# A change to a kernel

A Trainium2 kernel in Tile. Each change is traced through the code before it is run; then its result is given, and at the end why.

## The inputs

From the reference program:

~~~python
D_MODEL = 1024
BATCH = 1
SEQ = 512
DEPTH = 1
SSD_INNER = D_MODEL
SSD_HEAD_DIM = 64
SSD_HEADS = SSD_INNER // SSD_HEAD_DIM
SSD_GROUPS = 4
SSD_STATE = 128
SSD_CHUNK = 128
SSD_CONV = 4
SSD_BC = SSD_GROUPS * SSD_STATE
SSD_CONV_CH = SSD_INNER + 2 * SSD_BC
DT_MIN = 0.001
DT_MAX = 0.1
ATT_HEAD_DIM = 64
ATT_HEADS = D_MODEL // 128
ATT_INNER = ATT_HEADS * ATT_HEAD_DIM
Q_BLOCK = 128
N_GROUPS = 4
EXPERTS_PER_GROUP = 4
N_EXPERTS = N_GROUPS * EXPERTS_PER_GROUP
TOP_K = 2
EXPERT_FF = D_MODEL // 2
IN_SIZES = (SSD_INNER, SSD_CONV_CH, SSD_HEADS, ATT_INNER, ATT_INNER, ATT_INNER, ATT_HEADS, D_MODEL, D_MODEL)
N_IN = sum(IN_SIZES)
N_MOD = 6
DEEPNORM_ALPHA = (2 * DEPTH) ** 0.25
DEEPNORM_BETA = (8 * DEPTH) ** -0.25
LN_EPS = 1e-5
kernel_name = 'hybrid_ssd_fox_hmoe_deepnorm_adaln'
~~~

The reference program's inputs, by name, type and shape:

~~~text
x: float32 [1, 512, 1024]
c: float32 [1, 1024]
w_mod: float32 [1, 1024, 6144]
b_mod: float32 [1, 6144]
w_in: float32 [1, 1024, 6680]
conv_w: float32 [1, 4, 2048]
conv_b: float32 [1, 2048]
dt_bias: float32 [1, 16]
a_log: float32 [1, 16]
d_skip: float32 [1, 16]
ssd_norm_w: float32 [1, 1024]
forget_b: float32 [1, 8]
w_ssd_o: float32 [1, 1024, 1024]
w_att_o: float32 [1, 512, 1024]
w_o: float32 [1, 1024, 1024]
ln1_g: float32 [1, 1024]
ln1_b: float32 [1, 1024]
w_router_group: float32 [1, 1024, 4]
b_router_group: float32 [1, 4]
w_router_expert: float32 [1, 1024, 16]
b_router_expert: float32 [1, 16]
w_gate: float32 [1, 16, 1024, 512]
w_up: float32 [1, 16, 1024, 512]
w_down: float32 [1, 16, 512, 1024]
ln2_g: float32 [1, 1024]
ln2_b: float32 [1, 1024]
~~~

## The kernel

This version passes the check below. Parts that the changes do not touch are left out, as marked.

~~~python
from contextlib import ExitStack, contextmanager
import concourse.bass as bass
import concourse.tile as tile
from concourse import mybir
from concourse.bass import ds
from concourse.masks import make_identity
from concourse._compat import with_exitstack
F32 = mybir.dt.float32
F32R = mybir.dt.float32r
BF16 = mybir.dt.bfloat16
I32 = mybir.dt.int32
AF = mybir.ActivationFunctionType
ALU = mybir.AluOpType
AX = mybir.AxisListType
P = 128
S = 512
D = 1024
NT = S // P
KT = D // P
FF = 512
NE = 16
ALPHA = 2.0 ** 0.25
EPS = 1e-5
NEG = -1.0e30
BIG = 32768.0
UNIT = 512
EVAC = 400
DUE = 8, 4, 4
H = P // 2
INL = 3
MAXO = 10
class Chunk:
    def __init__(self, mem, tl, u0, n):
        self.mem, self.tl, self.u0, self.n = mem, tl, u0, n
        self.ap = mem.tiles[tl][:, u0 * UNIT:(u0 + n) * UNIT]
    def v(self, *dims):
        n = 1
        for d in dims:
            n *= d
        a = self.ap[:, :n]
        if len(dims) == 1:
            return a
        if len(dims) == 2:
            return a.rearrange("p (a b) -> p a b", b=dims[1])
        return a.rearrange("p (a b c) -> p a b c", b=dims[1], c=dims[2])
    def free(self):
        self.mem.free(self)
class Mem:
    def __init__(self, pool, name, n_units, dtype, per_tile=4, tags=()):
        self.tiles, self.state, self.clock, self.name, self.kept, self.packed = [], [], 0, name, 0, False
        while n_units > 0:
            n = min(per_tile, n_units)
            kw = dict(tag=tags[len(self.tiles)], bufs=1) if len(self.tiles) < len(tags) else {}
            self.tiles.append(pool.tile([P, n * UNIT], dtype, name=f"{name}{len(self.tiles)}", **kw))
            self.state.append([0] * n)
            n_units -= n
    def room(self, n, reserve=0):
        if sum(x is not None for st in self.state for x in st) < n + reserve:
            return False
        return any(None not in st[u:u + n] for st in self.state for u in range(0, len(st) - n + 1, n))
    def alloc(self, n):
        best = None
        for t, st in enumerate(self.state):
            for u in range(0, len(st) - n + 1, n):
                run = st[u:u + n]
                if None in run:
                    continue
                key = (n < 4 and t < self.kept, self.packed and None not in st, max(run), t, u)
                if best is None or key < best:
                    best = key
        if best is None:
            raise RuntimeError(f"{self.name}: no room for {n} units: {self.state}")
        t, u = best[-2:]
        for i in range(u, u + n):
            self.state[t][i] = None
        return Chunk(self, t, u, n)
    def free(self, ch):
        self.clock += 1
        for i in range(ch.u0, ch.u0 + ch.n):
            assert self.state[ch.tl][i] is None
            self.state[ch.tl][i] = self.clock
class Banks:
    def __init__(self, tiles):
        self.tiles, self.i = tiles, 0
    def get(self):
        self.i += 1
        return self.tiles[(self.i - 1) % len(self.tiles)]
@with_exitstack
def hybrid_layer(ctx: ExitStack, tc: tile.TileContext, A, out):
    nc = tc.nc
    cp = ctx.enter_context(tc.tile_pool(name="cp", bufs=1))
    psp = ctx.enter_context(tc.tile_pool(name="psp", bufs=1, space=bass.MemoryType.PSUM))
    banks = [psp.tile([P, 512], F32, name=f"bank{i}") for i in range(8)]
# ... lines 94 to 96 left out
    FM = Mem(cp, "fm", 52, F32)
    RM = Mem(cp, "rm", 48, F32R, tags=[f"both{n}" for n in range(12)])
# ... lines 99 to 104 left out
    def row_bcast(src, n, off=0):
        return bass.AP(tensor=src.tensor, offset=src.offset + off, ap=[[0, P], [1, n]])
# ... lines 107 to 121 left out
    def load_wdf():
        nc.sync.dma_start(wdf[:, :, 0:16], w_in_k[:, :, 3072:3088])
        nc.sync.dma_start(wdf[:, :, 16:24], w_in_k[:, :, 4624:4632])
    w_mod_k = w_mod.rearrange("(k p) n -> p k n", p=P)
    def mod_load(c0):
        raw = FM.alloc(4)
        nc.sync.dma_start(raw.v(KT, 256), w_mod_k[:, :, c0:c0 + 256])
        return raw
    def mod_pair(j, kh):
        raw = FM.alloc(4)
        for t, c0 in enumerate((D, 0)):
            nc.sync.dma_start(raw.v(4, 512)[:, :, t * 256:(t + 1) * 256],
                              w_mod_k[:, 4 * kh:4 * kh + 4, c0 + j * 256:c0 + (j + 1) * 256])
        return raw
    mod0 = [mod_pair(0, kh) for kh in range(2)]
    ident = cp.tile([P, P], F32, name="ident")
    make_identity(nc, ident)
    itf = cp.tile([P, P], F32, name="itf")
    nc.gpsimd.iota(itf, pattern=[[1, P]], base=0, channel_multiplier=0, allow_small_or_imprecise_dtypes=True)
    pcol = cp.tile([P, 1], F32, name="pcol")
    nc.gpsimd.iota(pcol, pattern=[[1, 1]], base=0, channel_multiplier=1, allow_small_or_imprecise_dtypes=True)
    tri = cp.tile([P, P], F32, name="tri")
    nc.vector.tensor_scalar(tri, itf, pcol, None, op0=ALU.is_ge)
    negm = cp.tile([P, P], F32, name="negm")
    nc.vector.tensor_scalar(negm, itf, pcol, NEG, op0=ALU.is_gt, op1=ALU.mult)
    ones = cp.tile([P, P], F32, name="ones")
    nc.vector.memset(ones, 1.0)
    epsc = cp.tile([P, 1], F32, name="epsc")
    nc.vector.memset(epsc, EPS)
    bias24 = cp.tile([P, 24], F32, name="bias24")
    nc.gpsimd.dma_start(bias24[:, 0:16], row_bcast(A["dt_bias"], 16))
    nc.gpsimd.dma_start(bias24[:, 16:24], row_bcast(A["forget_b"], 8))
    nega = cp.tile([P, 16], F32, name="nega")
    nc.gpsimd.dma_start(nega, row_bcast(A["a_log"], 16))
    dsr = cp.tile([P, 16], F32, name="dsr")
    nc.gpsimd.dma_start(dsr, row_bcast(A["d_skip"], 16))
    dsk = cp.tile([P, 8], F32, name="dsk")
# ... lines 159 to 161 left out
    cols = cp.tile([P, 112], F32, name="cols")
    colp = tr.get()
    nc.tensor.transpose(colp[:, 0:8], rc, ident[0:8, 0:8])
    nc.vector.tensor_copy(cols[:, 0:8], colp[:, 0:8])
    ctan = cp.tile([P, KT], F32, name="ctan")
    nc.scalar.activation(ctan, cols[:, 0:8], AF.Tanh, scale=0.5)
    cact = cp.tile([P, KT], F32, name="cact")
    nc.vector.scalar_tensor_tensor(cact, ctan, 1.0, cols[:, 0:8], op0=ALU.add, op1=ALU.mult)
    nc.vector.tensor_scalar(cact, cact, 0.5, None, op0=ALU.mult)
    colp = tr.get()
    nc.tensor.transpose(colp[:, 0:104], rw, ident[0:104, 0:104])
    nc.vector.tensor_copy(cols[:, 8:24], colp[:, 0:16])
    nc.vector.tensor_scalar(cols[:, 24:112], colp[:, 16:104], 0.5, None, op0=ALU.mult)
    rwc.free()
    def ln_stats(src, name):
        st = cp.tile([P, 2, 6], F32, name=f"st_{name}")
        mv = cp.tile([P, 4], F32, name=f"mv_{name}")
        for hf in range(2):
            nc.vector.bn_stats(st[:, hf, :], src[:, hf * 512:(hf + 1) * 512])
        nc.vector.bn_aggr(mv[:, 0:2], st)
        nc.scalar.activation(mv[:, 2:3], mv[:, 1:2], AF.Sqrt, bias=epsc)
        nc.vector.reciprocal(mv[:, 2:3], mv[:, 2:3])
        return mv
# ... lines 185 to 189 left out
    def split(hi, lo, src):
        ins = nc.scalar.copy(hi, src)
        nc.vector.tensor_tensor(lo, src, hi.bitcast(F32), op=ALU.subtract)
        return ins
    class Stream:
        def __init__(self):
            self.raws, self.parts, self.raw_of = [], [], {}
            self.nload = self.nsplit = self.ntake = 0
            self.load_ahead, self.split_ahead = 3, 2
        def add(self, units, loads, parts):
            for n, part in enumerate(parts):
                self.parts.append((len(self.raws), n == len(parts) - 1) + part)
            self.raws.append((units, loads))
        def load(self, upto, must):
            while self.nload < len(self.raws) and self.nload <= upto:
                units, loads = self.raws[self.nload]
                if self.nload > must and not FM.room(units):
                    return
                raw = FM.alloc(units)
                loads(raw)
                self.raw_of[self.nload] = raw
                self.nload += 1
        def pump(self):
            pos = self.ntake
            while True:
                if self.nsplit < len(self.parts):
                    at = self.parts[self.nsplit][0]
                    self.load(at + self.load_ahead, at if self.nsplit <= pos else -1)
                if self.nsplit >= len(self.parts) or self.nsplit > pos + self.split_ahead:
                    return
                r, last, units, view, shape = self.parts[self.nsplit]
                if r >= self.nload or (self.nsplit > pos and not RM.room(2 * units)):
                    return
                hi = RM.alloc(units)
                if self.nsplit > pos and not RM.room(units):
                    hi.free()
                    return
                lo = RM.alloc(units)
                hv, lv = hi.v(*shape), lo.v(*shape)
                with tc.issue_after(normed.ins):
                    split(hv, lv, view(self.raw_of[r]))
                if last:
# ... lines 232 to 234 left out
        def take(self):
            self.pump()
            self.ntake += 1
            r = self.parts[self.ntake - 1][1:]
            self.parts[self.ntake - 1] = (self.parts[self.ntake - 1][0],)
            return r
# ... lines 241 to 244 left out
        def loads(raw):
            r = raw.v(k_tiles, n * P)
            j = 0
            while j < n:
                m = 1
                while j + m < n and offs[j + m] == offs[j] + m * P:
                    m += 1
                ws.issued = nc.sync.dma_start(r[:, :, j * P:(j + m) * P], wk[:, :, offs[j]:offs[j] + m * P])
                j += m
        def view(j):
            return lambda raw: raw.v(k_tiles, n * P)[:, :, j * P:(j + 1) * P]
        u = k_tiles * P // UNIT
        ws.add(u * n, loads, [(u, view(j), (k_tiles, P)) for j in range(n)])
    def rows_of(w, k0, nk):
        return w.rearrange("(k p) n -> p k n", p=P)[:, k0:k0 + nk, :]
    def add_rows(w, k0, nk, n):
        def loads(raw):
            nc.sync.dma_start(raw.v(nk, n), rows_of(w, k0, nk))
        def view(t):
            return lambda raw: raw.v(2, D)[:, t, :]
        ws.add(4, loads, [(2, view(t), (D,)) for t in range(2)])
# ... lines 266 to 282 left out
    class Experts:
        def __init__(self, experts, raws):
            self.src = []
            for wg_, wu_, wd_ in experts:
                self.src += [(rows_of(w, k0, 4), 4, FF) for k0 in (0, 4) for w in (wg_, wu_)]
                self.src += [(rows_of(wd_, k0, 2), 2, D) for k0 in (0, 2)]
            self.raws, self.nload, self.ndrop = raws, 0, 0
        def load(self):
            while self.nload < len(self.src) and self.nload < self.ndrop + len(self.raws):
                src, nk, n = self.src[self.nload]
                nc.sync.dma_start(self.piece(self.nload).rearrange("p (a b) -> p a b", b=n), src)
                self.nload += 1
        def piece(self, n):
            return self.raws[n % len(self.raws)]
        def up(self, e, k):
            assert self.nload >= 6 * e + 4
            return [self.piece(6 * e + 2 * (k // 4) + n)[:, k % 4 * FF:(k % 4 + 1) * FF] for n in range(2)]
        def down(self, e, k):
            assert self.nload >= 6 * e + 6
            return [self.piece(6 * e + 4 + k // 2)[:, k % 2 * D + n * 512:k % 2 * D + (n + 1) * 512]
                    for n in range(2)]
        def drop(self, n):
            self.ndrop += n
            self.load()
    ew = Experts([(wg_all[e], wu_all[e], wd_all[e]) for e in range(NE)], [])
    modc = cp.tile([P, 16], F32, name="modc")
    def mod_sum(raws, accs):
        for k in range(KT):
            for raw, acc in zip(raws, accs):
                r = raw.v(KT, 256)[:, k, :]
                if k == 0:
                    nc.vector.tensor_scalar(acc, r, cact[:, 0:1], None, op0=ALU.mult)
                else:
                    nc.vector.scalar_tensor_tensor(acc, r, cact[:, k:k + 1], acc, op0=ALU.mult, op1=ALU.add)
        for raw in raws:
            raw.free()
    def mm3(pt, whi, wlo, act, nk, ks=None):
        for k in ks if ks is not None else range(nk):
            ah, al = act[k]
            nc.tensor.matmul(pt, whi[:, k, :], ah.ap, start=(k == 0), stop=False)
            nc.tensor.matmul(pt, whi[:, k, :], al.ap, start=False, stop=False)
            nc.tensor.matmul(pt, wlo[:, k, :], ah.ap, start=False, stop=(k == nk - 1))
    acc6 = banks[0:3] + banks[5:8]
    hT = []
    for j in range(4):
# ... lines 328 to 338 left out
        for t in range(4):
            nc.tensor.matmul(pt[:, t:t + 1], acc.ap[:, t * P:(t + 1) * P], ones[:, 0:1], start=True, stop=True)
        acc.free()
        for t, sc_ in enumerate((1, 0)):
            o = 8 * sc_ + 2 * j
            nc.vector.scalar_tensor_tensor(modc[:, o:o + 2], pt[:, 2 * t:2 * t + 2], float(sc_),
                                           cols[:, 8 + o:10 + o], op0=ALU.add, op1=ALU.add)
        if j == 3:
            load_wdf()
        ws.load(j, -1)
        for k in (2 * j, 2 * j + 1):
            pt = tr.get()
            for i in range(NT):
                nc.tensor.transpose(pt[:, i * P:(i + 1) * P], xts[i].v(D)[:, k * P:(k + 1) * P], ident)
            hi, lo, full = RM.alloc(1), RM.alloc(1), FM.alloc(1)
            nc.scalar.activation(hi.ap, pt, AF.Identity, bias=modc[:, k:k + 1], scale=modc[:, 8 + k:9 + k])
# ... lines 355 to 368 left out
    def proj(act, nk):
        hi, lo, hv, lv = ws.take()
        pt = mm.get()
        mm3(pt, hv, lv, act, nk)
        hi.free()
        lo.free()
        return pt
    hp = ExitStack()
    hp.enter_context(tc.high_priority(100000))
    wdrc = RM.alloc(1)
    wdr = wdrc.v(KT, 48)
# ... lines 380 to 382 left out
    i2 = cp.tile([48, 24], F32, name="i2")
    nc.vector.tensor_tensor(i2, ident[0:48, 0:24], ident[0:48, 24:48], op=ALU.add)
    pt = tr.get()
    for k in range(KT):
# ... lines 387 to 393 left out
    for c in range(NT):
        nc.tensor.matmul(dfp[:, c, :], dfT.ap[0:48, c * P:(c + 1) * P], i2, start=True, stop=True)
    dfT.free()
    smc, r64c = FM.alloc(2), FM.alloc(1)
    sm = {nm: smc.v(10, NT, 24)[:, n] for n, nm in
          enumerate(("pre", "npre", "u", "s", "s2", "pl", "sp", "a24", "tot", "dtoe"))}
    nc.vector.tensor_tensor(sm["pre"], dfp, bias24[:, None, :].to_broadcast([P, NT, 24]), op=ALU.add)
    nc.vector.tensor_scalar(sm["pre"][:, :, 16:24], sm["pre"][:, :, 16:24], -1.0, None, op0=ALU.mult)
# ... lines 402 to 419 left out
    a24f = sm["a24"].rearrange("p c n -> p (c n)")
    nc.tensor.matmul(pt[:, 0:96], tri, a24f, start=True, stop=True)
    nc.tensor.matmul(pt[:, 96:192], ones, a24f, start=True, stop=True)
    cs = pt[:, 0:96].rearrange("p (c n) -> p c n", n=24)
    nc.vector.tensor_copy(sm["tot"].rearrange("p c n -> p (c n)"), pt[:, 96:192])
    r64 = r64c.v(NT, 24)
    nc.vector.tensor_copy(r64, cs)
    fo = cp.tile([P, 8], F32, name="fo")
# ... lines 428 to 440 left out
    for c in range(NT):
        nc.tensor.transpose(pt[0:24, c * P:(c + 1) * P], r64[:, c, :], ident)
    rowsC = FM.alloc(1)
    nc.scalar.copy(rowsC.ap[0:24], pt[0:24])
    nc.gpsimd.dma_start(rowd, rowsC.ap[0:24])
    rowsC.free()
    def row_of(h):
        r = FM.alloc(1)
        nc.gpsimd.dma_start(r.ap, bass.AP(tensor=rowd.tensor, offset=rowd.offset + h * S, ap=[[0, P], [1, S]]))
        return r
    sums_of = {h: row_of(h) for h in range(2)}
    hp.close()
    def conv(pt, j):
        a = FM.alloc(1)
        t = FM.alloc(1)
        with tc.high_priority(EVAC):
            nc.scalar.copy(t.ap, pt)
            nc.scalar.activation(a.ap, pt, AF.Identity, bias=cols[:, 88 + j:89 + j], scale=cols[:, 72 + j:73 + j])
# ... lines 459 to 472 left out
    def proj_in():
        return ready.pop(0) if ready else proj(hT, KT)
    for g in range(4):
# ... lines 476 to 481 left out
        for t in range(2):
            pt = proj_in()
            th, z = FM.alloc(1), FM.alloc(1)
            with tc.high_priority(EVAC):
                nc.scalar.activation(th.ap, pt, AF.Tanh, scale=0.5)
                nc.scalar.copy(z.ap, pt)
# ... lines 488 to 491 left out
        for c in range(NT):
            nc.tensor.matmul(pt[:, c * P:(c + 1) * P], Bc.ap[:, c * P:(c + 1) * P], Cc.ap[:, c * P:(c + 1) * P],
                             start=True, stop=True)
        cbm = FM.alloc(1)
        nc.vector.tensor_tensor(cbm.v(NT, P), pt.rearrange("p (c l) -> p c l", l=P),
                                tri[:, None, :].to_broadcast([P, NT, P]), op=ALU.mult)
        pt = tr.get()
        for c in range(3):
            nc.tensor.transpose(pt[:, c * P:(c + 1) * P], Bc.ap[:, c * P:(c + 1) * P], ident)
        Bt = FM.alloc(1)
        nc.scalar.copy(Bt.ap[:, 0:384], pt[:, 0:384])
# ... lines 503 to 507 left out
        for c2 in range(2):
            pt = tr.get()
            for c in (2 * c2, 2 * c2 + 1):
                for t in range(2):
                    o = (c % 2) * 256 + t * P
                    nc.tensor.transpose(pt[:, o:o + P], xs[t].ap[:, c * P:(c + 1) * P], ident)
            pv = pt.rearrange("p (c h d) -> p c h d", c=2, h=4)
            hsl = slice(4 * g, 4 * g + 4)
# ... lines 516 to 524 left out
        for c in range(3):
            nc.tensor.matmul(pts[c // 2][:, (c % 2) * 256:(c % 2) * 256 + 256], Bt.ap[:, c * P:(c + 1) * P],
                             xde.v(4, 256)[:, c, :], start=True, stop=True)
        Bt.free()
        xde.free()
# ... lines 530 to 536 left out
        for t in range(2):
            j = 2 * g + t
            Ms = []
            E = FM.alloc(1)
            for h in range(2 * j + 2, 2 * j + 4):
                sums_of[h] = row_of(h)
            for hh in range(2):
                h = 2 * j + hh
                M = sums_of.pop(h)
# ... lines 546 to 554 left out
            for c in range(1, NT):
                nc.tensor.matmul(po[:, c * P:(c + 1) * P], sv[:, c - 1, t * P:(t + 1) * P],
                                 Cc.ap[:, c * P:(c + 1) * P], start=True, stop=True)
            nc.vector.tensor_tensor(E.ap[:, P:], po[:, P:], E.ap[:, P:], op=ALU.mult)
            py = sc.get()
            for c in range(NT):
                for hh in range(2):
                    nc.tensor.matmul(py[hh * 64:(hh + 1) * 64, c * P:(c + 1) * P], xdv[:, c, 2 * t + hh, :],
                                     Ms[hh].ap[:, c * P:(c + 1) * P], start=True, stop=True)
            y = FM.alloc(1)
            nc.vector.scalar_tensor_tensor(y.ap, xs[t].ap, dsk[:, j:j + 1], py, op0=ALU.mult, op1=ALU.add)
# ... lines 566 to 585 left out
    pt = tr.get()
    nc.tensor.matmul(pt, ones, ssq.ap, start=True, stop=True)
    nc.scalar.activation(ssq.ap, pt, AF.Sqrt, bias=epsc, scale=1.0 / (4.0 * D))
    nc.vector.reciprocal(ssq.ap, ssq.ap)
# ... lines 590 to 602 left out
    for j in range(4):
# ... lines 604 to 608 left out
        for c in range(NT):
            nc.tensor.transpose(pt[:, c * P:(c + 1) * P], vv.ap[:, c * P:(c + 1) * P], ident)
        vt = FM.alloc(1)
        nc.scalar.copy(vt.ap, pt)
        vv.free()
        po = banks[2]
        mxs = cp.tile([P, 2, NT, 2], F32, name=f"mxs{j}")
# ... lines 616 to 625 left out
        for i in range(NT):
            w = (i + 1) * P
            pss = [sc.get(), sc.get()]
            for (hh, hs), ps in zip(heads, pss):
                nc.tensor.matmul(ps[:, 0:w], q.ap[hs, i * P:(i + 1) * P], kk.ap[hs, 0:w], start=True, stop=True)
            PTs = []
            for (hh, hs), ps in zip(heads, pss):
                L = FM.alloc(1)
# ... lines 634 to 640 left out
                sm_ = mxs[:, hh, i, 1:2]
                nc.vector.tensor_reduce(mx, L.ap[:, 0:w], axis=AX.X, op=ALU.max, negate=True)
                nc.scalar.activation(L.ap[:, 0:w], L.ap[:, 0:w], AF.Exp, bias=mx, accum_out=sm_)
                nc.vector.reciprocal(sm_, sm_)
                nc.vector.tensor_scalar(L.ap[:, 0:w], L.ap[:, 0:w], sm_, None, op0=ALU.mult)
                pp = tr.get()
                for c in range(i + 1):
                    nc.tensor.transpose(pp[:, c * P:(c + 1) * P], L.ap[:, c * P:(c + 1) * P], ident)
                L.free()
                PT = FM.alloc(1)
# ... lines 651 to 670 left out
    br = cp.tile([P, 20], F32, name="br")
    wr = cp.tile([P, KT, 20], F32, name="wr")
    with tc.issue_after(ws.issued.ins):
        nc.sync.dma_start(wr[:, :, 0:4], A["w_router_group"][0].rearrange("(k p) n -> p k n", p=P))
        nc.sync.dma_start(wr[:, :, 4:20], A["w_router_expert"][0].rearrange("(k p) n -> p k n", p=P))
# ... lines 676 to 679 left out
    def mod_row(idx, plus, row, col=None):
        def piece(j):
# ... lines 682 to 687 left out
            pt = tr.get()
            nc.tensor.matmul(pt[:, 0:256], ones, a, start=True, stop=True)
            if col is not None:
                for t in range(2):
                    nc.tensor.matmul(pt[:, 256 + t:257 + t], a[:, t * P:(t + 1) * P], ones[:, 0:1],
                                     start=True, stop=True)
                nc.vector.tensor_scalar(col[:, 2 * j:2 * j + 2], pt[:, 256:258], plus, None, op0=ALU.add)
            nc.vector.tensor_scalar(row[:, j * 256:(j + 1) * 256], pt[:, 0:256], plus, None, op0=ALU.add)
# ... lines 696 to 699 left out
    col2 = cp.tile([P, 2, KT], F32, name="col2")
# ... lines 701 to 704 left out
    def some(due):
        while todo and len(todo) > 16 - due:
            todo.pop(0)()
# ... lines 708 to 754 left out
    def rtile(nm, shape, dt=F32):
        if dt is I32:
            return cp.tile(shape, dt, name=f"rt_{nm}")
        n = 1
        for d in shape[1:]:
            n *= d
        w = n if dt is F32 else -(-n // 2)
        a = rtc[0][:, rtc[1]:rtc[1] + w]
        if dt is not F32:
            a = a.bitcast(dt)[:, 0:n]
        rtc[1] += -(-w // 2) * 2
        for ax_ in range(len(shape) - 1, 1, -1):
            a = a.rearrange("p (a b) -> p a b", b=shape[ax_]) if ax_ == len(shape) - 1 else \
                a.rearrange("p (a b) c -> p a b c", b=shape[ax_])
        return a
# ... lines 770 to 776 left out
    half = rtile("half", [P, 1])
    nc.vector.tensor_scalar(half, pcol, float(H), None, op0=ALU.is_ge)
    nc.vector.tensor_scalar(itb[:, 0:H], itf[:, 0:H], 1.0, None, op0=ALU.add)
    nc.vector.tensor_copy(itb[:, H:P], itb[:, 0:H])
    itbs = [itb] + [rtile(f"itb{t}", [P, P], BF16) for t in range(1, INL)]
    for t in range(1, INL):
        nc.vector.tensor_scalar(itbs[t], itb, float(t * H), None, op0=ALU.add)
    aux = rtile("aux", [P, NT, NE, 5], BF16)
    pcol2 = rtile("pcol2", [P, 1])
    nc.vector.tensor_scalar(pcol2, pcol, 2.0, None, op0=ALU.mult)
    nc.vector.tensor_copy(aux[:, :, :, 0], pcol2.unsqueeze(2).to_broadcast([P, NT, 16]))
    for c in range(NT):
        nc.vector.memset(aux[:, c, :, 1], float(2 * c * P) - BIG)
    bigb = rtile("bigb", [P, 5], BF16)
    nc.vector.memset(bigb, 0.0)
# ... lines 792 to 802 left out
    for _ in range(3):
        ew.raws.append(FM.alloc(4).ap)
    ew.load()
    lgg, lge = rtile("lgg", [P, NT, 4]), rtile("lge", [P, NT, 16])
    gm, m1c, m2c, tmx = (rtile(n, [P, NT]) for n in ("gm", "m1c", "m2c", "tmx"))
# ... lines 808 to 815 left out
        def over(a, m):
            return a[:, sl].unsqueeze(2).to_broadcast([P, n, m])
        def first_max(mx, src, t, m):
            nc.vector.tensor_reduce(mx[:, sl], src, axis=AX.X, op=ALU.max)
            if n == 1:
                nc.vector.scalar_tensor_tensor(t[:, sl], src, mx[:, sl], rev[:, None, 0:m], op0=ALU.is_equal,
                                               op1=ALU.mult)
            else:
                nc.vector.tensor_tensor(t[:, sl], src, over(mx, m), op=ALU.is_equal)
                nc.vector.tensor_tensor(t[:, sl], t[:, sl], rev[:, None, 0:m].to_broadcast([P, n, m]), op=ALU.mult)
            nc.vector.tensor_reduce(tmx[:, sl], t[:, sl], axis=AX.X, op=ALU.max)
# ... lines 827 to 846 left out
    def ranks(sl):
        for i in range(sl.start, sl.stop):
            pr = brk[:, i * 20:(i + 1) * 20]
            for c in range(i):
                nc.tensor.matmul(pr, onesb, selb[:, c, :], start=(c == 0), stop=False)
            nc.tensor.matmul(pr, trisb, selb[:, i, :], start=(i == 0), stop=True)
        pr = brk[:, 20 * sl.start:20 * sl.stop].rearrange("p (c n) -> p c n", n=20)
        nc.vector.scalar_tensor_tensor(rk[:, sl], pr,
                                       1.0, selb[:, sl], op0=ALU.add, op1=ALU.mult)
    @contextmanager
    def in_order(engines):
        traced = nc.cur_bb.bb.instructions
        n, prev = len(traced), {}
        yield
        for ins in traced[n:]:
            if ins.engine in engines:
                if ins.engine in prev:
                    tc.add_manual_dep(ins, prev[ins.engine], mybir.DependencyInfo(
                        mybir.DependencyClass.NoSync, mybir.DependencyReason.DATA), reason="in_order")
                prev[ins.engine] = ins.name
    h2s, h2Ts, wps = [None] * NT, [None] * NT, [None] * NT
    def w_o(i):
        wps[i] = [mm2.get(), mm2.get()]
        tsl = slice(i * P, (i + 1) * P)
        for halves in ((0,), (1,)) if i == NT - 1 else ((0, 1),):
            for k in range(KT):
                mh, ml = mg[k]
                wh, wl = wo[k][0:2]
                for sta, mov in ((mh, wh), (mh, wl), (ml, wh)):
                    for hf in halves:
                        nc.tensor.matmul(wps[i][hf], sta.ap[:, tsl], mov.ap[:, hf * 512:(hf + 1) * 512],
                                         start=(k == 0 and sta is mh and mov is wh),
                                         stop=(k == KT - 1 and sta is ml))
    def norms(i):
        r, mv = xrs[i], cp.tile([P, 8], F32, name=f"mv_{i}")
        h2s[i] = FM.alloc(2)
        h2, junk = h2s[i].v(D), jk.v(D)
        for hf in range(2):
            hs = slice(hf * 512, (hf + 1) * 512)
            nc.vector.tensor_tensor(h2[:, hs], wps[i][hf], gt1[:, hs], op=ALU.mult)
        nc.vector.scalar_tensor_tensor(r, r, ALPHA, h2, op0=ALU.mult, op1=ALU.add, accum_out=mv[:, 0:1])
        for n, (dst, gain, bias, acc) in enumerate(((r, ln1g, ln1b, mv[:, 4:5]), (h2, sc2, sh2, None))):
            m_, v_ = mv[:, 4 * n + 1:4 * n + 2], mv[:, 4 * n + 2:4 * n + 3]
            nc.vector.tensor_scalar(m_, mv[:, 4 * n:4 * n + 1], -1.0 / D, None, op0=ALU.mult)
# ... lines 891 to 893 left out
            nc.vector.reciprocal(v_, v_)
            if acc is not None:
                nc.vector.scalar_tensor_tensor(dst, h2, v_, bias, op0=ALU.mult, op1=ALU.add, accum_out=acc)
            else:
                nc.vector.scalar_tensor_tensor(dst, h2, v_, bias, op0=ALU.mult, op1=ALU.add)
        nc.gpsimd.dma_start(h2d[i * P:(i + 1) * P, :], h2)
    def transposed(i):
        h2Ts[i] = FM.alloc(2)
        h2T, h2 = h2Ts[i].v(D), h2s[i].v(D)
        for hf in range(2):
            pt = tr.get()
            for k in range(4):
                nc.tensor.transpose(pt[:, k * P:(k + 1) * P], h2[:, (4 * hf + k) * P:(4 * hf + k + 1) * P], ident)
            nc.scalar.copy(h2T[:, hf * 512:(hf + 1) * 512], pt)
        h2s[i].free()
    def logits(i):
        h2T = h2Ts[i].v(D)
        for k in range(KT):
            nc.tensor.matmul(blg[:, i * 20:(i + 1) * 20], h2T[:, k * P:(k + 1) * P], wr[:, k, :],
                             start=(k == 0), stop=(k == KT - 1))
        h2Ts[i].free()
    def keep_x1(i):
        r = xrs[i]
        nc.scalar.mul(r, r, ALPHA)
        nc.gpsimd.dma_start(moed[i * P:(i + 1) * P, :], r)
    ET = mybir.EngineType
    i3, h3 = NT - 1, [slice(hf * 512, (hf + 1) * 512) for hf in range(2)]
    st3 = cp.tile([P, 2, 6], F32, name="st3")
    mv3 = cp.tile([P, 4], F32, name="mv3")
    t3, h23 = [], []
    def stat3():
        nc.vector.bn_aggr(mv3[:, 0:2], st3)
        nc.scalar.activation(mv3[:, 2:3], mv3[:, 1:2], AF.Sqrt, bias=epsc)
        nc.vector.reciprocal(mv3[:, 2:3], mv3[:, 2:3])
    def last_sum():
        t, r = t3[0].v(D), xrs[i3]
        for hf, hs in enumerate(h3):
            nc.vector.tensor_tensor(t[:, hs], wps[i3][hf], gt1[:, hs], op=ALU.mult)
            nc.vector.scalar_tensor_tensor(r[:, hs], r[:, hs], ALPHA, t[:, hs], op0=ALU.mult, op1=ALU.add)
            nc.vector.bn_stats(st3[:, hf, :], r[:, hs])
        stat3()
    def last_norms():
        t, r = t3[0].v(D), xrs[i3]
        for hf, hs in enumerate(h3):
            nc.vector.scalar_tensor_tensor(r[:, hs], r[:, hs], mv3[:, 0:1], ln1g[:, hs], op0=ALU.subtract, op1=ALU.mult)
            nc.vector.scalar_tensor_tensor(r[:, hs], r[:, hs], mv3[:, 2:3], ln1b[:, hs], op0=ALU.mult, op1=ALU.add)
            nc.vector.bn_stats(st3[:, hf, :], r[:, hs])
        stat3()
        nc.vector.scalar_tensor_tensor(mv3[:, 3:4], mv3[:, 0:1], -1.0, mv3[:, 2:3], op0=ALU.mult, op1=ALU.mult)
        for hf, hs in enumerate(h3):
            nc.scalar.activation(t[:, hs], r[:, hs], AF.Identity, bias=mv3[:, 3:4], scale=mv3[:, 2:3])
    def last_h2():
        h23.append(FM.alloc(2))
        h2, h2T = h23[0].v(D), h2Ts[i3].v(D)
        for hf, hs in enumerate(h3):
            pt = tr.get()
            for k in range(4 * hf, 4 * hf + 4):
                nc.tensor.transpose(pt[:, k % 4 * P:(k % 4 + 1) * P], h2T[:, k * P:(k + 1) * P], ident)
            nc.scalar.copy(h2[:, hs], pt)
            nc.scalar.dma_start(h2d[i3 * P:(i3 + 1) * P, hs], h2[:, hs])
    def last_logits():
        t = t3[0].v(D)
        h2Ts[i3] = FM.alloc(2)
        h2T = h2Ts[i3].v(D)
        for hf in range(2):
            pt = tr.get()
            for k in range(4 * hf, 4 * hf + 4):
                nc.tensor.transpose(pt[:, k % 4 * P:(k % 4 + 1) * P], t[:, k * P:(k + 1) * P], ident)
            for k in range(4 * hf, 4 * hf + 4):
                nc.scalar.activation(h2T[:, k * P:(k + 1) * P], pt[:, k % 4 * P:(k % 4 + 1) * P], AF.Identity,
                                     bias=col2[:, 1, k:k + 1], scale=col2[:, 0, k:k + 1])
        for k in range(KT):
            nc.tensor.matmul(blg3[:, 0:20], h2T[:, k * P:(k + 1) * P], wr[:, k, :], start=(k == 0), stop=(k == KT - 1))
    bgu, bys, bhid, bix = (banks[0], banks[1], banks[1]), [banks[2], banks[6]], banks[5], banks[7]
    h2d2 = h2d.rearrange("s (h d) -> (s h) d", h=2)
    moed2 = moed.rearrange("s (h d) -> (s h) d", h=2)
    xgs, xTs, sgs, yos, ohs = {}, {}, [], [], []
    hidT = []
    kinds = (0, 0), (0, 1), (1, 0), (1, 1), (0, 2)
    def clear_early(BM):
        for et in kinds:
            xgs[et] = BM.alloc(1).ap
        sgs.extend(BM.alloc(1).ap for _ in range(2))
        for a in (*xgs.values(), *sgs):
            nc.gpsimd.memset(a, 0.0)
    def setup_experts():
        for c_ in (gt1c, sc2c, sh2c):
            c_.free()
        FM.packed = True
        for et in kinds:
            xTs[et] = FM.alloc(1).ap
        xgs[1, 2], xTs[1, 2] = xgs[0, 2], xTs[0, 2]
        yos.extend(FM.alloc(1).ap for _ in range(2))
        hidT.append(FM.alloc(1).v(4, H))
# ... lines 988 to 990 left out
        while FM.room(4):
            ew.raws.append(FM.alloc(4).ap)
        ew.raws.append(xrc[1].ap)
        ew.load()
    ixs = [[rtile(f"ix{e}{t}", [P, 1], I32) for t in range(INL)] for e in range(3)]
    gws = [[rtile(f"gw{e}{t}", [P, 1]) for t in range(INL)] for e in range(3)]
    ixl = [rtile(f"ixl{e}", [P, 1], I32) for e in range(2)]
    gwl = [rtile(f"gwl{e}", [P, 1]) for e in range(2)]
    rkx = rtile("rkx", [P, NT])
    def onehots(oh, ranks, slots):
        for c in range(NT):
            nc.vector.tensor_scalar(oh[:, c, :], slots, ranks[:, c:c + 1], None, op0=ALU.is_equal)
    def tokens(oh, au, ix, gw, xg, n0=0, n1=5, at=128):
        pi = bix[:, at + n0:at + n1]
        nc.tensor.matmul(pi, onesb, bigb[:, n0:n1], start=True, stop=False)
        for c in range(NT):
            nc.tensor.matmul(pi, oh[:, c, :], au(c)[:, n0:n1], start=False, stop=(c == NT - 1))
        if n0 == 0:
            nc.vector.tensor_scalar(ix, bix[:, at:at + 1], bix[:, at + 1:at + 2], half, op0=ALU.add, op1=ALU.add)
            nc.gpsimd.indirect_dma_start(out=xg, out_offset=None, in_=h2d2,
                                         in_offset=bass.IndirectOffsetOnAxis(ap=ix[:, 0:1], axis=0),
                                         bounds_check=2 * S - 1, oob_is_err=False)
        if n1 == 5:
            nc.vector.tensor_reduce(gw, bix[:, at + 2:at + 5], axis=AX.X, op=ALU.add)
    def oh_of(e, t):
        return ohs[t if e or t == 2 else 3 + t]
    def tile_ranks(e, t):
        onehots(oh_of(e, t), rk[:, :, e], itbs[t])
    def tile_tokens(e, t, n0=0, n1=5):
        tokens(oh_of(e, t), lambda c: aux[:, c, e, :], ixs[e % 3][t], gws[e % 3][t], xgs[e % 2, t], n0, n1,
               128 + 8 * (e % 2 * 3 + t))
    def x_columns(xg, xT):
        pt = tr.get()
        for b in range(4):
            nc.tensor.transpose(pt[:, b * P:(b + 1) * P], xg[:, b * P:(b + 1) * P], ident)
        nc.scalar.copy(xT, pt)
    def gates_of_all():
        ge = rtile("ge", [P, NT, 4])
        nc.vector.tensor_tensor(ge, lgg, gm.unsqueeze(2).to_broadcast([P, NT, 4]), op=ALU.subtract)
        nc.scalar.activation(ge, ge, AF.Exp)
        gp, ew, p1, p2 = (rtile(n, [P, NT]) for n in ("gp", "ew", "p1", "p2"))
        nc.vector.tensor_tensor(ew, m2c, m1c, op=ALU.subtract)
        nc.scalar.activation(ew, ew, AF.Exp)
        nc.vector.tensor_tensor(oh2, selb[:, :, 0:16], oh1, op=ALU.subtract)
        nc.vector.tensor_reduce(gp, ge, axis=AX.X, op=ALU.add)
        nc.vector.scalar_tensor_tensor(p1, ew, 1.0, gp, op0=ALU.add, op1=ALU.mult)
        nc.vector.reciprocal(p1, p1)
        nc.vector.tensor_tensor(p2, p1, ew, op=ALU.mult)
        nc.vector.tensor_tensor(oh1, oh1, p1.unsqueeze(2).to_broadcast([P, NT, 16]), op=ALU.mult)
        nc.vector.tensor_tensor(oh2, oh2, p2.unsqueeze(2).to_broadcast([P, NT, 16]), op=ALU.mult)
        gates = rtile("gates", [P, NT, 16])
        nc.vector.tensor_tensor(gates, oh1, oh2, op=ALU.add)
        for t in range(3):
            nc.vector.tensor_copy(aux[:, :, :, 2 + t], gates)
            if t < 2:
                nc.vector.tensor_tensor(gates, gates, aux[:, :, :, 2 + t], op=ALU.subtract)
    NB = S // H - INL
    cnt = rtile("cnt", [P, 16])
    cnti = rtile("cnti", [P, 17], I32)
    ext = rtile("ext", [P, NB, 16])
    nov = rtile("nov", [P, 1])
    pc = banks[1][:, 0:20]
    def counts(c0, c1):
        for c in range(c0, c1):
            nc.tensor.matmul(pc, onesb, selb[:, c, :], start=(c == 0), stop=(c == NT - 1))
    def over_counts():
        nc.vector.tensor_copy(cnt, pc[:, 0:16])
        nc.vector.tensor_copy(cnti[:, 0:16], cnt)
        for b in range(NB):
            nc.vector.tensor_scalar(ext[:, b, :], cnt, float((b + INL) * H) + 0.5, None, op0=ALU.is_gt)
        nc.vector.tensor_reduce(nov, ext, axis=AX.XY, op=ALU.add)
        nc.vector.tensor_copy(cnti[:, 16:17], nov)
    jk = FM.alloc(2)
    t3.append(FM.alloc(2))
    first3, last1 = slice(0, NT - 1), slice(NT - 1, NT)
    with in_order((ET.PE, ET.DVE, ET.Activation)):
        for i in range(NT):
            w_o(i)
            if i in (1, 2):
                norms(i - 1)
                keep_x1(i - 1)
        norms(2)
        keep_x1(2)
        for hi, lo in mg:
            hi.free()
            lo.free()
        for t in wo:
            t[0].free()
            t[1].free()
        for st_ in RM.state:
            st_[:] = [None] * 4
        BM = Mem(cp, "bm", 48, F32, tags=[f"both{n}" for n in range(12)])
        BM.packed = True
        clear_early(BM)
        while BM.room(4):
            ew.raws.append(BM.alloc(4).ap)
        ew.raws.append(xrc[0].ap)
        ew.load()
        jk.free()
        transposed(0)
        transposed(1)
        last_sum()
        logits(0)
        transposed(2)
        logits(1)
        logits(2)
        last_norms()
        ew.raws.append(ln1c.ap)
        ew.load()
        route(first3)
        last_logits()
        keep_x1(i3)
        ranks(first3)
        counts(0, NT - 1)
        last_h2()
        for c_ in (t3[0], h23[0], h2Ts[i3]):
            c_.free()
        setup_experts()
        route(last1)
        ranks(last1)
        counts(NT - 1, NT)
        early = [(e, t) for e in range(2) for t in range(2)]
        for e, t in early:
            tile_ranks(e, t)
            tile_tokens(e, t, 0, 2)
        over_counts()
        for t in range(2):
            x_columns(xgs[0, t], xTs[0, t])
        gates_of_all()
        nc.vector.tensor_copy(gt2[H:P, 0:512], gt2[H:P, 512:1024])
    gt2h = gt2[:, 0:512]
    def up(strm, e, xT, bank):
        for k in range(KT):
            for n, w in enumerate(strm.up(e, k)):
                nc.tensor.matmul(bank[n * H:(n + 1) * H], xT[:, (2 * (k % 4) + k // 4) * H:(2 * (k % 4) + k // 4 + 1) * H],
                                 w, start=(k == 0), stop=(k == KT - 1))
    def hidden(bank, sg):
        nc.scalar.activation(sg[H:P], bank[0:H], AF.Silu)
        nc.vector.tensor_tensor(sg[H:P], sg[H:P], bank[H:P], op=ALU.mult)
    def hidden_columns(sg):
        for t in range(4):
            nc.tensor.transpose(bhid[:, t * P:(t + 1) * P], sg[:, t * P:(t + 1) * P], ident)
        nc.vector.tensor_copy(hidT[0], bhid.rearrange("p (k s) -> p k s", s=P)[:, :, H:P])
    def down(strm, e, bank):
        for k in range(4):
            for n, w in enumerate(strm.down(e, k)):
                nc.tensor.matmul(bank[n * H:(n + 1) * H], hidT[0][:, k, :], w, start=(k == 0), stop=(k == 3))
    def add(bank, yo, ix, gw):
        nc.vector.scalar_tensor_tensor(yo, bank, gw, gt2h, op0=ALU.mult, op1=ALU.mult)
        nc.gpsimd.indirect_dma_start(out=moed2, in_=yo, in_offset=None, compute_op=ALU.add,
                                     out_offset=bass.IndirectOffsetOnAxis(ap=ix[:, 0:1], axis=0),
                                     bounds_check=2 * S - 1, oob_is_err=False)
    def body(e, t):
        bank, by, yo, sg = bgu[t], bys[t % 2], yos[t % 2], sgs[t % 2]
        with in_order((ET.PE, ET.DVE, ET.Activation)):
            if t == 0:
                if e + 2 < NE:
                    for u in range(2):
                        tile_ranks(e + 2, u)
                tile_ranks(e, 2)
            if t == 1:
                tile_tokens(e, 2)
            up(ew, e, xTs[e % 2, t], bank)
            if e == 0 and t == 0:
                for e_, t_ in early:
                    tile_tokens(e_, t_, 2, 5)
            hidden(bank, sg)
            nc.vector.tensor_copy(ixl[e % 2], ixs[e % 3][t])
            nc.vector.tensor_copy(gwl[e % 2], gws[e % 3][t])
            if t:
                down(ew, e, by)
                add(by, yo, ixs[e % 3][t - 1], gws[e % 3][t - 1])
            elif e:
                down(ew, e - 1, by)
                add(by, yo, ixl[1 - e % 2], gwl[1 - e % 2])
                ew.drop(2)
            if t == 0 and e + 1 < NE:
                for u in range(2):
                    x_columns(xgs[1 - e % 2, u], xTs[1 - e % 2, u])
            if t == 1:
                x_columns(xgs[e % 2, 2], xTs[e % 2, 2])
            hidden_columns(sg)
            if t == 0 and e + 2 < NE:
                for u in range(2):
                    tile_tokens(e + 2, u)
    n_toks = [nc.values_load(cnti[0:1, e:e + 1], min_val=0, max_val=S) for e in range(NE)]
    n_over = nc.values_load(cnti[0:1, 16:17], min_val=0, max_val=MAXO)
    n_raw = len(ew.raws)
    assert n_raw >= 18
    for e in range(NE):
        body(e, 0)
        with tc.If(n_toks[e] > H):
            body(e, 1)
            with tc.If(n_toks[e] > 2 * H):
                body(e, 2)
        if e + 1 < NE:
            ew.drop(4)
    down(ew, NE - 1, bys[0])
    add(bys[0], yos[0], ixl[(NE - 1) % 2], gwl[(NE - 1) % 2])
    spare = [ew.piece(6 * (NE - 3) + n) for n in range(18)]
    ms, gs = ([spare[6 + 2 * a + i // 2][:, i % 2 * D:(i % 2 + 1) * D] for i in range(NT)] for a in range(2))
    ln2g, ln2b = spare[10][:, 0:D], spare[11][:, 0:D]
    nc.sync.dma_start(ln2g, row_bcast(A["ln2_g"], D))
    nc.sync.dma_start(ln2b, row_bcast(A["ln2_b"], D))
    rtc[:] = spare[10][:, D:2 * D], 0
    cum, own, start_ = (rtile(n, [P, 16]) for n in ("cum", "own", "start"))
    done, ohe = (rtile(n, [P, MAXO, 16]) for n in ("done", "ohe"))
    oe, ob = (rtile(n, [P, MAXO]) for n in ("oe", "ob"))
    oei = rtile("oei", [P, MAXO], I32)
    rkt = rtile("rkt", [P, NT, 16])
    auxt = rtile("auxt", [P, NT, 5, 16])
    auxf = rtile("auxf", [P, NT, 5])
    auxc = rtile("auxc", [P, NT, 5], BF16)
    def over_tables():
        nc.vector.tensor_reduce(own, ext.rearrange("p b e -> p e b"), axis=AX.X, op=ALU.add)
        nc.vector.tensor_copy(cum, own)
        for e in range(1, 16):
            nc.vector.tensor_tensor(cum[:, e:e + 1], cum[:, e:e + 1], cum[:, e - 1:e], op=ALU.add)
        nc.vector.tensor_tensor(start_, cum, own, op=ALU.subtract)
        nc.vector.tensor_tensor(done, cum[:, None, :].to_broadcast([P, MAXO, 16]),
                                itf[:, 0:MAXO].unsqueeze(2).to_broadcast([P, MAXO, 16]), op=ALU.is_le)
        nc.vector.tensor_reduce(oe, done, axis=AX.X, op=ALU.add)
        nc.vector.tensor_tensor(ohe, itf[:, None, 0:16].to_broadcast([P, MAXO, 16]),
                                oe.unsqueeze(2).to_broadcast([P, MAXO, 16]), op=ALU.is_equal)
        nc.vector.tensor_tensor(done, ohe, start_[:, None, :].to_broadcast([P, MAXO, 16]), op=ALU.mult)
        nc.vector.tensor_reduce(ob, done, axis=AX.X, op=ALU.add)
        nc.vector.tensor_tensor(ob, itf[:, 0:MAXO], ob, op=ALU.subtract)
        nc.vector.tensor_scalar(ob, ob, float(H), float(INL * H), op0=ALU.mult, op1=ALU.add)
        nc.vector.tensor_scalar(oe, oe, 15.0, None, op0=ALU.min)
        nc.vector.tensor_copy(oei, oe)
    def over(t):
        if t == 0:
            over_tables()
        e_reg = nc.sync.value_load(oei[0:1, t:t + 1], min_val=0, max_val=NE - 1)
        strm = Experts([[w[ds(e_reg, 1)].rearrange("e k n -> (e k) n") for w in (wg_all, wu_all, wd_all)]], spare[0:6])
        strm.load()
        nc.vector.tensor_tensor(rkt, rk[:, :, 0:16], ohe[:, t:t + 1, :].to_broadcast([P, NT, 16]), op=ALU.mult)
        nc.vector.tensor_reduce(rkx, rkt, axis=AX.X, op=ALU.add)
# ... lines 1229 to 1235 left out
        tokens(ohs[0], lambda c: auxc[:, c, :], ixs[0][0], gws[0][0], xgs[0, 0])
        x_columns(xgs[0, 0], xTs[0, 0])
        up(strm, 0, xTs[0, 0], bgu[0])
        hidden(bgu[0], sgs[0])
        hidden_columns(sgs[0])
        down(strm, 0, bys[1])
        add(bys[1], yos[1], ixs[0][0], gws[0][0])
    with ExitStack() as nest:
        for t in range(MAXO):
            nest.enter_context(tc.If(n_over > t))
            over(t)
    for i in range(NT):
        nc.sync.dma_start(ms[i], moed[i * P:(i + 1) * P, :])
    mvs = [cp.tile([P, 4], F32, name=f"mv_y{i}") for i in range(NT)]
    with in_order((ET.DVE, ET.Activation)):
        nc.scalar.activation(mvs[0][:, 3:4], epsc, AF.Sqrt)
        for i in range(NT):
            st = cp.tile([P, 2, 6], F32, name=f"st_y{i}")
            mv = mvs[i]
            for hf in range(2):
                nc.vector.bn_stats(st[:, hf, :], ms[i][:, hf * 512:(hf + 1) * 512])
            nc.vector.bn_aggr(mv[:, 0:2], st)
            nc.scalar.activation(mv[:, 2:3], mv[:, 1:2], AF.Sqrt, bias=epsc)
# ... lines 1259 to 1262 left out
_INS = ['x', 'c', 'w_mod', 'b_mod', 'w_in', 'conv_w', 'conv_b', 'dt_bias', 'a_log', 'd_skip', 'ssd_norm_w',
        'forget_b', 'w_ssd_o', 'w_att_o', 'w_o', 'ln1_g', 'ln1_b', 'w_router_group', 'b_router_group',
        'w_router_expert', 'b_router_expert', 'w_gate', 'w_up', 'w_down', 'ln2_g', 'ln2_b']
def kernel(**inputs):
    import numpy as _np
    import concourse.bacc as _bacc
    import concourse.tile as _tile
    from concourse import mybir as _mybir
    from concourse.bass_utils import run_bass_kernel_spmd as _run
    nc = _bacc.Bacc("TRN2", target_bir_lowering=False, num_devices=1)
    arrays, args = {}, {}
    for name in _INS:
        a = _np.ascontiguousarray(inputs[name])
        arrays[f"in_{name}"] = a
        args[name] = nc.dram_tensor(f"in_{name}", a.shape, _mybir.dt.from_np(a.dtype), kind="ExternalInput").ap()
    out = nc.dram_tensor("out_0", (1, S, D), F32, kind="ExternalOutput").ap()
    with _tile.TileContext(nc) as tc:
        hybrid_layer(tc, args, out)
    r = _run(nc, [arrays], core_ids=[0])
    return r.results[0]["out_0"]
~~~

## The check

Each version is built for the chip and then run in the instruction-level simulator with its race detector on. The run must end, and the outputs must be finite and agree with the reference within bounds. A version can fail by a data race, a semaphore race, a deadlock, NaN or inf, wrong values, a read of memory that it has not written, or a refusal by the build. The simulator fills memory that was never written with NaN and refuses most reads of bytes that still belong to an earlier tile. Tile gives a tile its slot at its first write; tiles of one tag take their slots in the order in which the code first writes them, while other ready work may be reordered; a deadlock over slots is found when the kernel is built. The race detector takes semaphore waits and drains, with what follows from them, as order. Queue order serves between TensorE's matmuls and transposes, except in the row-tile case below; on another engine it does not order a compute instruction's write after an earlier compute instruction's read, whatever the distance. It also counts as data races, when nothing orders them, two engines on one PSUM bank and 32-partition quadrant, reads included; two matmuls from different row tiles of one tiling mode into one bank and quadrant; and two Pool instructions in which different Q7 cores both read or both write the same 16 partitions, the cores being counted from each operand's start partition. A wait on an engine's compute instruction covers its earlier compute instructions. Most reads of SBUF or PSUM bytes last written under another tensor's name are refused, padding included.

## Change 1, to the kernel above

~~~diff
--- before.py
+++ after.py
@@ -26,7 +26,7 @@
 UNIT = 512
 EVAC = 400
 DUE = 8, 4, 4
-H = P // 2
+H, Q = P // 2, P // 4
 INL = 3
 MAXO = 10
 class Chunk:
@@ -1047,6 +1047,7 @@
     NB = S // H - INL
     cnt = rtile("cnt", [P, 16])
     cnti = rtile("cnti", [P, 17], I32)
+    fewi = rtile("fewi", [P, INL * 16], I32)
     ext = rtile("ext", [P, NB, 16])
     nov = rtile("nov", [P, 1])
     pc = banks[1][:, 0:20]
@@ -1060,6 +1061,8 @@
             nc.vector.tensor_scalar(ext[:, b, :], cnt, float((b + INL) * H) + 0.5, None, op0=ALU.is_gt)
         nc.vector.tensor_reduce(nov, ext, axis=AX.XY, op=ALU.add)
         nc.vector.tensor_copy(cnti[:, 16:17], nov)
+        for t in range(INL):
+            nc.vector.tensor_scalar(fewi[:, t * 16:(t + 1) * 16], cnt, float(t * H + Q) + 0.5, None, op0=ALU.is_lt)
     jk = FM.alloc(2)
     t3.append(FM.alloc(2))
     first3, last1 = slice(0, NT - 1), slice(NT - 1, NT)
@@ -1124,12 +1127,28 @@
             for n, w in enumerate(strm.up(e, k)):
                 nc.tensor.matmul(bank[n * H:(n + 1) * H], xT[:, (2 * (k % 4) + k // 4) * H:(2 * (k % 4) + k // 4 + 1) * H],
                                  w, start=(k == 0), stop=(k == KT - 1))
+    def up_few(strm, e, xT, bank):
+        for k in range(KT):
+            at = (2 * (k % 4) + k // 4) * H
+            for n, w in enumerate(strm.up(e, k)):
+                for hf in range(2):
+                    o = n * H + hf * Q
+                    nc.tensor.matmul(bank[o:o + Q, 0:256], xT[:, at:at + Q], w[:, hf * 256:(hf + 1) * 256],
+                                     start=(k == 0), stop=(k == KT - 1), tile_position=(0, o))
     def hidden(bank, sg):
         nc.scalar.activation(sg[H:P], bank[0:H], AF.Silu)
         nc.vector.tensor_tensor(sg[H:P], sg[H:P], bank[H:P], op=ALU.mult)
-    def hidden_columns(sg):
-        for t in range(4):
-            nc.tensor.transpose(bhid[:, t * P:(t + 1) * P], sg[:, t * P:(t + 1) * P], ident)
+    def hidden_columns(sg, is_few=None):
+        with ExitStack() as arms:
+            if is_few is not None:
+                with tc.If(is_few > 0) as few:
+                    for t in range(4):
+                        o = H + t // 2 * Q
+                        nc.tensor.matmul(bhid[:, t * P + H:t * P + H + Q], sg[:, t % 2 * P:(t % 2 + 1) * P],
+                                         ident[:, o:o + Q], start=True, stop=True)
+                arms.enter_context(few.Else())
+            for t in range(4):
+                nc.tensor.transpose(bhid[:, t * P:(t + 1) * P], sg[:, t * P:(t + 1) * P], ident)
         nc.vector.tensor_copy(hidT[0], bhid.rearrange("p (k s) -> p k s", s=P)[:, :, H:P])
     def down(strm, e, bank):
         for k in range(4):
@@ -1142,7 +1161,8 @@
                                      bounds_check=2 * S - 1, oob_is_err=False)
     def body(e, t):
         bank, by, yo, sg = bgu[t], bys[t % 2], yos[t % 2], sgs[t % 2]
-        with in_order((ET.PE, ET.DVE, ET.Activation)):
+        engines = ET.PE, ET.DVE, ET.Activation
+        with in_order(engines):
             if t == 0:
                 if e + 2 < NE:
                     for u in range(2):
@@ -1150,7 +1170,11 @@
                 tile_ranks(e, 2)
             if t == 1:
                 tile_tokens(e, 2)
+        with tc.If(few_of[t][e] > 0) as few:
+            up_few(ew, e, xTs[e % 2, t], bank)
+        with few.Else():
             up(ew, e, xTs[e % 2, t], bank)
+        with in_order(engines):
             if e == 0 and t == 0:
                 for e_, t_ in early:
                     tile_tokens(e_, t_, 2, 5)
@@ -1169,12 +1193,15 @@
                     x_columns(xgs[1 - e % 2, u], xTs[1 - e % 2, u])
             if t == 1:
                 x_columns(xgs[e % 2, 2], xTs[e % 2, 2])
-            hidden_columns(sg)
+        hidden_columns(sg, few_of[t][e])
+        with in_order(engines):
             if t == 0 and e + 2 < NE:
                 for u in range(2):
                     tile_tokens(e + 2, u)
     n_toks = [nc.values_load(cnti[0:1, e:e + 1], min_val=0, max_val=S) for e in range(NE)]
     n_over = nc.values_load(cnti[0:1, 16:17], min_val=0, max_val=MAXO)
+    few_of = [[nc.values_load(fewi[0:1, t * 16 + e:t * 16 + e + 1], engines=(ET.PE,), min_val=0, max_val=1)
+               for e in range(NE)] for t in range(INL)]
     n_raw = len(ew.raws)
     assert n_raw >= 18
     for e in range(NE):
~~~

### Trace

1. Hunks in order.
- `Q = 32` is added beside `H = 64`.
- `fewi` is a new I32 tile [128, 48] from `cp`.
- `over_counts` writes `fewi` as `cnt < t*64 + 32.5`.
- `up_few` issues matmuls into `bank[o:o+Q, 0:256]` with `tile_position=(0, o)`.
- `hidden_columns` gains an If arm of four fp32 matmuls into `bhid` (banks[5]); the transposes move into the Else arm.
- `body` splits `in_order` into three pieces and puts `up_few`/`up` under If/Else.
- `few_of` holds 48 `values_load` results, for PE only.

2. `fewi`. `rtile` with I32 returns `cp.tile`, 192 bytes per partition, which is small. Writes for t = 0, 1, 2 cover columns 0:16, 16:32, 32:48 with thresholds 32.5, 96.5, 160.5. They follow `tensor_copy(cnt, pc[:, 0:16])` on DVE. `over_counts()` is traced before `few_of`, so each read `fewi[0:1, t*16+e]` (last index 47) has a writer under that name. The output is a 4-byte dtype in SBUF with values 0 or 1, inside `max_val=1`.

3. Meaning of the flag. Tile t of expert e holds ranks 64t+1 to 64t+64. The flag is set when cnt ≤ 64t+32, so the live slots are 0 to 31. About 1024 assignments over 16 experts give a mean near 64. At t=0 most experts take Else; at t=1 counts 65 to 96 take the few arm. Both arms are likely to run.

4. `up_few` operands. `xT` block b holds 128 columns: half 0 slots 0..63, then half 1 slots 0..63. `at` for k=0 is 0, for k=4 is 64, for k=7 is (6+1)·64 = 448. `xT[:, at:at+32]` is slots 0..31 of that block: [128, 32] stationary. The moving operand is [128, 256]. `o` takes 0, 32 (gate, FF halves) and 64, 96 (up). The output start partition equals the column position, as the Trainium skill's page "TensorE: Matmul & The Clock Gate" requires. The row position is 0 throughout, so no two row tiles meet in one bank.

5. Do the four open groups clear one another's bits? Each has `start=(k == 0)`. The Trainium skill's page "PSUM — Partial Sum Buffer" states that a first matmul clears bits over the bank only on the quadrants it writes. Each group has M=32 and owns one quadrant, 0 to 3. For k=1..7 each adds onto its own bits. For e=0, t=1 the bank is banks[1], where `pc` lived; its reader `over_counts` ran before, and the start flag resets the bits.

6. `hidden` is unchanged and reads `bank[0:H]` and `bank[H:P]` over all 512 columns, while `up_few` writes only 0:256. Are columns 256:512 unwritten? banks[0] and banks[1] are in `acc6`; which of them `mm`, `mm2`, `tr`, `sc` use is in lines left out. The printed `mm3(pt, ...)` writes whole banks of 512 columns, and the Else arm `up` writes all 128×512 of the same tile. The tiles `bank0`, `bank1` keep one name for the whole kernel. So the columns hold older finite values if any full projection used these banks, which `acc6 = banks[0:3] + banks[5:8]` suggests and the print does not prove. The product lands in `sg[64:128, 256:512]`.

7. Does that stale part travel? In the few arm the stationary operand is `sg[:, 0:128]` or `sg[:, 128:256]`; columns 256:512 are never read. Rows 0:64 of `sg` are zero from `clear_early`; rows 64:128 at columns 0:256 are fresh. No stale entry meets a zero of `ident`. After `hidden`, `sg[64+s, c]` is the hidden value of slot s at FF c, and `sg[96+s, c]` at FF 256+c, because Silu moves partitions 0:64 to 64:128 and the up half lies at 64:128 in the same order.

8. Few-arm matmuls: out[c, s] = sg[o+s, (t%2)·128+c]. t=0: o=64, FF 0..127, `bhid` columns 64:96. t=1: o=64, FF 128..255, columns 192:224. t=2: o=96, `sg` columns 0:128, FF 256..383, columns 320:352. t=3: o=96, FF 384..511, columns 448:480. This is the layout `down` expects at `hidT[0][:, k, :]`. Each matmul is start and stop alone, so clearing bits harms no data.

9. The copy reads `bhid[..., 64:128]` of each block, but the few arm writes only 64:96. Columns 96:128 keep older banks[5] data: an earlier transpose output from an Else trip, or older projection results. If body(0,0) took the few arm the data would come from the earlier phase, under the same name `bank5`. These columns are stationary columns in `down`, so they affect only output partitions 32..63 and 96..127. Those are empty slots: `oh` is zero there, `pi` keeps the `bigb` term, and `add` drops rows past `bounds_check=2 * S - 1` with `oob_is_err=False`. The line that sets the large entry of `bigb` is left out; the −BIG in `aux[..., 1]` implies it. Their `gw` is 0, and finite times 0 is finite.

10. Which flag goes with which `down`? `hidden_columns(sg, few_of[t][e])` uses the same register as the `up` choice, and the deferred `down` of the next body reads all 64 columns of `hidT[0]` with the `ix` of that same tile. In `over`, `is_few` is None and the transposes run as before. `tile_tokens(e+2, u)` still follows; `ix` slots e%3 are untouched.

11. Order lost by the split. `in_order` added only NoSync edges; data edges come from tile access history. The up matmuls write `bank` after the previous `hidden` reads on ACT and DVE, and the `bhid` matmuls follow a DVE read and precede another. These waits now cross an If whose arms hold PE instructions only. Both arms write the same tiles, and Tile derives the waits on them; whether the two arms, with 32 against 16 matmuls, leave equal semaphore counts is builder behaviour that the Trainium skill does not say. `in_order` takes `nc.cur_bb.bb.instructions` at entry, and no If lies inside any piece, so each piece sees one block.

12. Registers. `few_of` makes 48 values live on PE at once, loaded before the loop, on top of 16 `n_toks` and `n_over`: 65 at the first body. The number of sequencer registers is not printed and the Trainium skill does not say. A refusal is possible here but cannot be shown. A second open point is whether an If accepts a condition held on PE alone; `engines=(ET.PE,)` matches arms that contain only PE work.

13. Weighing. Indices, quadrants and flags trace correctly, and stale data reaches only dropped slots. No printed line gives a certain fault. The largest doubt is a build refusal from 65 live values or the PE-only condition; next come the reads of `bank[:, 256:512]` and `bhid` columns 96:128. The riskiest access is the `bhid` copy, closed by the bounds check in `add`. The forecast is a pass, held with low confidence.

Verdict before the run: it passes the check (chance of passing: 50 in 100).

### Result

The version passed the check.

## Why change 1 passed

A near version read memory that it had not written, or went out of bounds:

~~~text
RuntimeError: Attempt to read data for sbuf tensor rt_cnti_3501 (id: 76) accessed memory that's uninitialized
~~~

From that version to this one (the hunks that bear on the fault; 4 others are left out):

~~~diff
--- before.py
+++ after.py
@@ -1047,5 +1047,6 @@
     NB = S // H - INL
     cnt = rtile("cnt", [P, 16])
-    cnti = rtile("cnti", [P, 33], I32)
+    cnti = rtile("cnti", [P, 17], I32)
+    fewi = rtile("fewi", [P, INL * 16], I32)
     ext = rtile("ext", [P, NB, 16])
     nov = rtile("nov", [P, 1])
@@ -1061,4 +1062,6 @@
         nc.vector.tensor_reduce(nov, ext, axis=AX.XY, op=ALU.add)
         nc.vector.tensor_copy(cnti[:, 16:17], nov)
+        for t in range(INL):
+            nc.vector.tensor_scalar(fewi[:, t * 16:(t + 1) * 16], cnt, float(t * H + Q) + 0.5, None, op0=ALU.is_lt)
     jk = FM.alloc(2)
     t3.append(FM.alloc(2))
@@ -1188,5 +1201,6 @@
     n_toks = [nc.values_load(cnti[0:1, e:e + 1], min_val=0, max_val=S) for e in range(NE)]
     n_over = nc.values_load(cnti[0:1, 16:17], min_val=0, max_val=MAXO)
-    few_of = [[nc.values_load(cnti[0:1, 17:18], engines=(ET.PE,), min_val=0, max_val=1) for t in range(INL)] for e in range(NE)]
+    few_of = [[nc.values_load(fewi[0:1, t * 16 + e:t * 16 + e + 1], engines=(ET.PE,), min_val=0, max_val=1)
+               for e in range(NE)] for t in range(INL)]
     n_raw = len(ew.raws)
     assert n_raw >= 18
~~~

The easiest place to break was the new flag that picks the arm. The rule comes from the check and the message: most reads need an earlier write of those bytes under that tile's name, and a `values_load` is such a read.

In the near version `cnti` was widened to `[P, 33]` and `few_of` loaded `cnti[0:1, 17:18]`. `over_counts` wrote only `cnti[:, 0:16]` and `cnti[:, 16:17]`, so column 17 had no writer. The message names the tile, `rt_cnti_3501`, and not the instruction; that load is the only one shown that reaches past column 16. The loads of `n_toks` and `n_over` stand in both versions and stay within columns 0 to 16.

This version reads `fewi[0:1, t * 16 + e:t * 16 + e + 1]`, last index 2·16+15 = 47. The line `tensor_scalar(fewi[:, t * 16:(t + 1) * 16], cnt, ...)` writes columns 0:16, 16:32 and 32:48 before `few_of` is traced.

The values hold because the four groups of `up_few` each own one quadrant (`o` = 0, 32, 64, 96). The Trainium skill's page "PSUM — Partial Sum Buffer" states that a first matmul clears bits only on the quadrants it writes. The few arm of `hidden_columns` reads only `sg[:, 0:256]`, the fresh columns. On the chip: not run.

The trace in hindsight. Step 2 decided it: every `fewi` column up to 47 has a writer before its load. 

The result settles the doubts of steps 11 and 12 for the build and the simulator: 65 loaded values, a condition held on PE alone and arms of 32 against 16 matmuls were accepted. It also shows that no read named in steps 6 and 9 was refused on these inputs.

Step 6 rested on left-out lines for the earlier writers of banks[0] and banks[1]. Step 9 did so for banks[5] and the large entry of `bigb`. Step 3 guessed the counts; no message shows which arms ran. Step 13 named the `bhid` copy as riskiest, whereas the near version failed at the flag load.

To carry over. When a change adds a `values_load` to steer a new `tc.If`, list the columns it reads for the first and last index and find the instruction that writes each of them, under that tile's name, before the load.
